# A change to a kernel

A Trainium2 kernel in raw Bass. Each change is traced through the code before it is run; then its result is given, and at the end why.

## The inputs

From the reference program:

~~~python
D_MODEL = 1024
BATCH = 1
SEQ = 256
DEPTH = 1
ROPE_THETA = 500000.0
NORM_EPS = 1e-6
BLOCK_Q = 128
MLA_HEADS = 8
MLA_NOPE_DIM = 64
MLA_ROPE_DIM = 32
MLA_QK_DIM = MLA_NOPE_DIM + MLA_ROPE_DIM
MLA_V_DIM = 64
MLA_Q_RANK = 384
MLA_KV_RANK = 256
MLA_WIDTH = MLA_HEADS * MLA_V_DIM
DIFF_HEADS = 4
DIFF_HEAD_DIM = 64
DIFF_V_DIM = 2 * DIFF_HEAD_DIM
DIFF_ROT_DIM = DIFF_HEAD_DIM // 4
DIFF_QK_WIDTH = DIFF_HEADS * 2 * DIFF_HEAD_DIM
DIFF_WIDTH = DIFF_HEADS * DIFF_V_DIM
N_BRANCHES = 2
IN_SIZES = (MLA_Q_RANK, MLA_KV_RANK, MLA_ROPE_DIM, DIFF_QK_WIDTH, DIFF_QK_WIDTH, DIFF_WIDTH, N_BRANCHES * D_MODEL)
IN_WIDTH = MLA_Q_RANK + MLA_KV_RANK + MLA_ROPE_DIM + 2 * DIFF_QK_WIDTH + DIFF_WIDTH + N_BRANCHES * D_MODEL
FFN_HIDDEN = ((-(-8 * D_MODEL // 3) + 255) // 256) * 256
GRID_W = 64
CTX_LEN = 256
D_MIX = D_MODEL
D_POOL = D_MIX // 2
POOL_WINDOWS = (2, 4, 8, 16)
POOL_GW = D_POOL // len(POOL_WINDOWS)
D_ATTN = D_MIX - D_POOL
NA_HEADS = 8
NA_KH_MAX = 8
def setup_inputs(seed=0):
    out = dict(first_inputs(seed))
    for name, value in second_inputs(seed + 1).items():
        if name != "x":
            out[name + "_2"] = value
    return out
def setup_inputs(seed=0):
    import zlib
    import numpy as np
    out = dict(_drawn_inputs(seed))
    spreads = {}
    factors = {'norm_mix_g': 2.706,
     'b_gate': 2.768,
     'mla_q_norm_g': 8.0,
     'mla_kv_norm_g': 8.0,
     'diff_lambda_k1': 8.0,
     'diff_lambda_q2': 8.0,
     'diff_subln_g': 5.108,
     'norm_ffn_g': 3.403,
     'ada_b_2': 4.395,
     'norm1_g_2': 4.705,
     'pool_scale_2': 2.796,
     'na_rpb_2': 8.0,
     'norm2_g_2': 8.6}
    for name, (base, spread) in spreads.items():
        noise = np.random.default_rng([zlib.crc32(name.encode()), seed]).standard_normal(out[name].shape)
        drawn = base * np.exp(spread * noise) if base else spread * noise
        out[name] = jnp.asarray(drawn.astype(out[name].dtype))
    for name, factor in factors.items():
        out[name] = (out[name] * factor).astype(out[name].dtype)
    return out
~~~

## The kernel

This version passes the check below. Parts that the changes do not touch are left out, as marked.

~~~python
import math
import numpy as np
import concourse.bass as bass
from concourse import mybir
from concourse.alu_op_type import AluOpType as ALU
F32 = mybir.dt.float32
F32R = mybir.dt.float32r
U32 = mybir.dt.uint32
I32 = mybir.dt.int32
BF16 = mybir.dt.bfloat16
ACT = mybir.ActivationFunctionType
AXX = mybir.AxisListType.X
P = 128
D = 1024
T = 256
NT = T // P
DC = D // P
# ... lines 18 to 46 left out
SLOT = 2 * BLOCK
POOL_SHARE = dict(lat=0, d=0, uq=0, ukv=0, gate=0, b_mla=0, b_diff=0, w_out=0, early=-4, early_G=1, ctx_in2=1, w_gate=0, w_up=0, down=0, wq=1)
AHEAD = 3
UNIT = 256
# ... lines 51 to 57 stand in the diff
OFF = dict(
    gates_T=0, dq=4096, dk=5120, dv=6144, lat=7168, qm=8512, kv=10048, km=12096, lat_hi=13632, lat_lo=14912,
    qm_T=16192, km_T=18240, dq_T=20288, dk_T=21312, o_mla=22336, o_diff=23360,
    xres=24384, xs=26432, score_bufs=26432, prob_T=28480, rope_tmp=29504, rope=30016, small=30304, posi=52288, turns=52296,
    oa_hi=7168, oa_lo=8192, ob_hi=9216, ob_lo=10240, merged=16192, merged_hi=12096, merged_lo=14144,
    c_rows=30688, ada_junk=(51520, 52344), ada_bufs=(0, 1024, 2048, 3072, 47104, 48128, 49152, 12288, 18432, 19456, 20480), ctx_junk=14336,
    ctx_hi=8192, ctx_lo=10240, zx=12288, zc=16384, q_T=18432, k_T=19456, kc_T=20480, attn=21504, pooled_T=22528,
    mix_hi=0, mix_lo=2048, g1row=5120, g2row=30720, band=6144, pool_w=23552, shifted=28480,
# ... lines 66 to 72 stand in the diff
    def __init__(self, sem, order=None):
        self.sem, self.count, self.fixed = sem, 0, order is not None
        self.number = {key: n + 1 for n, key in enumerate(order or ())}
    def at(self, *key):
        return self.sem, self.number[key]
    def inc(self, *key):
        self.count += 1
        if self.fixed:
            assert self.number[key] == self.count, (key, self.count)
        else:
            self.number[key] = self.count
        return self.sem, 1
# ... lines 85 to 87 left out
    def wait_ge(self, sem, value):
        if value > self.passed.get(id(sem), 0):
            self.eng.wait_ge(sem, value)
            self.passed[id(sem)] = value
# ... lines 92 to 98 left out
        self.key, self.src, self.kc, self.n, self.split = key, src, kc, n, split
N_UNITS = NKEYS * NKEYS // UNIT
N_FFN = FFN // UNIT
EARLY_BESIDE_SELECT = SELECT_ORDER.count("E")
EARLY = EARLY_BESIDE_SELECT + EARLY_BESIDE_G
HOT_BUFS = 2
N_WARM, LO_FIRST = 22, 2
N_FILL = 14
WIDE_ROWS, NARROW = 4, 4
# ... lines 108 to 114 stand in the diff
V_LAG = HID_BUFS - 1
N_LATE = N_UNITS - EARLY
UNIT_ORDER = [0] + [v for k in range(N_LATE) for v in (EARLY + k, *range(1 + k * (EARLY - 1) // N_LATE, 1 + (k + 1) * (EARLY - 1) // N_LATE))]
def ring_plan(a, parked_x, parked_g2):
# ... lines 119 to 128 left out
    def plain(key, src, kc, n, before=0):
# ... lines 130 to 165 left out
    for u in range(EARLY):
        panel(("uT", u), a["peer_uT"], D, UNIT * u, UNIT)
    for at in range(N_UNITS + V_LAG):
        if at < N_UNITS and UNIT_ORDER[at] >= EARLY:
            panel(("uT", UNIT_ORDER[at]), a["peer_uT"], D, UNIT * UNIT_ORDER[at], UNIT)
        if at >= V_LAG:
            rows_of(("v", at - V_LAG), a["peer_v"], UNIT * UNIT_ORDER[at - V_LAG])
    plain(("end_x",), parked_x.rearrange("(t p) d -> p t d", p=P), 2, D)
    plain(("end_g2",), parked_g2, 1, D)
    plain(("end_g",), a["final_g"].partition_broadcast(P), 1, D)
    return plan
# ... lines 177 to 183 stand in the diff
        yield "u", EARLY_BESIDE_SELECT + b // 2, b % 2
        if b == PICKS_FROM - 1:
            yield "picks", 0, 0
        while q * (n_blocks - G_FROM) < (b + 1 - G_FROM) * N_G:
            yield "G", q, 0
            q += 1
def attention_order(items, pieces):
    done = 0
    for i in range(items + 3):
        for what, n in (("scores", i), ("exp", i - 1), ("turn", i - 2), ("values", i - 3)):
            if 0 <= n < items:
                yield what, n
        while done < pieces and done * (items + 1) < (i + 1) * pieces:
# ... lines 197 to 207 left out
def build(nc, a, out, parked_x, parked_g2, parked_units):
    from contextlib import ExitStack
    ctx = ExitStack()
    with ctx:
        sem = lambda name: ctx.enter_context(nc.semaphore(name))
# ... lines 213 to 236 left out
        for i, b in enumerate(plan):
            if b.split:
# ... lines 239 to 241 left out
                if kind == "uT" and b.key[1] < EARLY:
                    kind = "early" if b.key[1] < EARLY_BESIDE_SELECT else "early_G"
# ... lines 244 to 264 left out
        use_of, n_used, idle_banks = {}, [0] * 8, list(range(8))
        def psum(*key):
            return banks[use_of[key][0]]
        def full(*key):
            b, n = use_of[key]
            return bank_full[b], n + 1
        def freed(*key):
            b, n = use_of[key]
            return bank_free[b], n + 1
        def fills(*key):
            return bank_full[use_of[key][0]], 1
        def gives(*key):
            return bank_free[use_of[key][0]], 1
# ... lines 278 to 282 left out
        squared = Events(sem("squared"))
        rms_done = Events(sem("rms_done"), pairs_of(("x",)) + [("lat", 0), ("lat", 1), ("lat", 2), ("lat", 3), ("od", 0)]
                          + pairs_of(("ffn", "ctx", "mid", "mix", "peer", "end")))
        x4 = Events(sem("x4"), [(t, h) for t in range(NT) for h in range(2)])
        mean_done = Events(sem("mean_done"))
        scaled = [Events(sem(f"scaled{t}"), pairs_of(("x", "ffn", "peer"), 2)) for t in range(NT)]
        ctx_scaled, mix_scaled = (Events(sem(n), [(t, h) for t in range(NT) for h in range(2)]) for n in ("ctx_scaled", "mix_scaled"))
        chunk_lo = Events(sem("chunk_lo"), pairs_of(SHIFTED, 4))
        normed = Events(sem("normed"), pairs_of(("end",)))
        hi_out = Events(sem("hi_out"))
        trig = Events(sem("trig"))
        angle = Events(sem("angle"), [("sin",), ("cos",)])
        lam_step = Events(sem("lam_step"), [("dots",), ("minus",)])
        lam_exp, silu_c = Events(sem("lam_exp")), Events(sem("silu_c"))
        lat_scaled = Events(sem("lat_scaled"), [(t, j) for t in range(NT) for j in range(2)])
        rope_done = Events(sem("rope_done"), pairs_of(("kpe", "dq", "dk", "qm")))
        km_nope = Events(sem("km_nope"), [(t,) for t in range(NT)])
        km_pe = Events(sem("km_pe"), [(t,) for t in range(NT)])
        att_max, att_exp, att_inv = (Events(sem(n), att_items) for n in ("att_max", "att_exp", "att_inv"))
        od_mixed = Events(sem("od_mixed"), [(h, qb) for h in range(DIFF_H) for qb in range(NT)])
        od_scaled = Events(sem("od_scaled"), [(t, h) for t in range(NT) for h in range(DIFF_H)])
        gate_open = Events(sem("gate_open"))
        unit_gelu = Events(sem("unit_gelu"), [(u,) for u in UNIT_ORDER if u >= EARLY])
        merged_sum, merged_lo = (Events(sem(n), [(j,) for j in range(4)]) for n in ("merged_sum", "merged_lo"))
        ada_done = Events(sem("ada_done"), ADA_STEPS)
        mod_done = Events(sem("mod_done"), [(n,) for n in ("csh1", "csc1", "sh1", "sc1", "g1", "sh2", "sc2", "g2")])
        hid_gated = Events(sem("hid_gated"), units[N_FFN:])
        hid_hi = Events(sem("hid_hi"))
        hid_lo = Events(sem("hid_lo"), units)
        best_done = Events(sem("best_done"))
        cand_done = Events(sem("cand_done"), [(h,) for h in range(PE_H)])
        places_eq = Events(sem("places_eq"))
        places_done = Events(sem("places_done"), [(h,) for h in range(PE_H - 1)])
        picked = Events(sem("picked"), [(h,) for h in range(PE_H)] + [("weight",)])
        top_exp, top_sub = Events(sem("top_exp")), Events(sem("top_sub"), [()])
        hot_eq, hot_hi, hot_done = (Events(sem(n), [(q,) for q in range(N_G)]) for n in ("hot_eq", "hot_hi", "hot_done"))
        G_hi = Events(sem("G_hi"), [(q, j0) for q in range(N_G) for j0 in range(0, TG, TG_BANK)])
        x_in = [sem(f"x{t}_in") for t in range(NT)]
        const_in, cols_in, pos_in, lam_in, subln_in, keys_in, band_in, pool_w_in, x_parked, g2_parked, out_stored = (
            sem(n) for n in ("const_in", "cols_in", "pos_in", "lam_in", "subln_in", "keys_in", "band_in", "pool_w_in",
                             "x_parked", "g2_parked", "out_stored"))
        c_in = sem("c_in")
# ... lines 325 to 331 stand in the diff
        xres, posi = place("xres", NT * D), place("posi", NT, I32)
        n_stat = [0]
        def stat_col(n=1):
            o = n_stat[0]
# ... lines 336 to 362 left out
        act_T = Pair(by_chunk(act_words[:, 0:DC * T]), by_chunk(act_words[:, DC * T:2 * DC * T]))
# ... lines 364 to 389 left out
        for key, n in ADA_POINTS:
# ... lines 391 to 395 left out
        for m in range(N_ADA):
            use = min(block for step, block in ada_block.items() if step[0] == m)
# ... lines 398 to 434 left out
        early_buf = [place(f"early{i}", 512, F32, o) for i, o in enumerate(OFF["early"])]
# ... lines 436 to 461 left out
        CAUSAL_ORDER = list(attention_order(N_CAUSAL, 14))
        NA_ORDER = list(attention_order(N_NA, 10))
# ... lines 464 to 466 left out
        def tensor_program(e):
            pe = Waits(e)
            def take(*key, among=range(8)):
                b = next(b for b in idle_banks if b in among)
                idle_banks.remove(b)
                use_of[key] = (b, n_used[b])
                n_used[b] += 1
                if n_used[b] > 1:
                    pe.wait_ge(bank_free[b], n_used[b] - 1)
                return banks[b]
            def give(*key):
                idle_banks.append(use_of[key][0])
            def norm_turns(stage, chunks=range(DC // 2)):
                for c2 in chunks:
                    bank = take("norm", stage, c2)
# ... lines 482 to 491 left out
            def token_panel(key, x, ready, by_token=False):
                first_i, last_i = span[key][0], span[key][-1]
                n = plan[first_i].n
                opened = [take(key, t) for t in range(NT)]
                k0 = 0
                for i in span[key]:
                    hi, lo, kb = cut_of(i, "hi"), cut_of(i, "lo"), plan[i].kc
                    for tiles in ((0,), (1,)) if by_token and i == last_i else (range(NT),):
                        pe.wait_ge(*hi_of(i))
                        for t in tiles:
                            for k in range(kb):
                                pe.wait_ge(*ready[k0 + k])
# ... lines 504 to 518 left out
            def feature_panel(key, x, ready, among=range(8)):
                first_i, last_i = span[key][0], span[key][-1]
                bank = take(key, among=among)
                k0 = 0
                for i in span[key]:
                    hi, lo, kb = cut_of(i, "hi"), cut_of(i, "lo"), plan[i].kc
                    pe.wait_ge(*hi_of(i))
                    for j in range(2):
                        for k in range(kb):
                            pe.wait_ge(*ready[k0 + k])
                            for part in (x.hi, x.lo):
                                e.matmul(bank[:, j * T:(j + 1) * T], hi[:, k, j * P:(j + 1) * P], part[:, k0 + k, :],
                                         start=i == first_i and j == 0 and k == 0 and part is x.hi, stop=False, skip_group_check=True)
                    pe.wait_ge(*lo_of(i))
                    for j in range(2):
                        for k in range(kb):
                            ins = e.matmul(bank[:, j * T:(j + 1) * T], lo[:, k, j * P:(j + 1) * P], x.hi[:, k0 + k, :],
                                           start=False, stop=i == last_i and j == 1 and k == kb - 1, skip_group_check=True)
                    k0 += kb
                    if i < last_i:
                        ins.then_inc(*frees(i))
                        yield
# ... lines 541 to 549 stand in the diff
                    first, last = i == span[key][0], i == span[key][-1]
                    pe.wait_ge(*hi_of(i))
                    for j in range(2):
                        for k in range(kb):
                            pe.wait_ge(*ready[k0 + k])
                            e.matmul(bank[j][:, :].rearrange("p (w t) -> p w t", w=2), hi[:, k, j * P:(j + 1) * P], act_both[:, k0 + k],
                                     start=first and k == 0, stop=False, skip_group_check=True)
                    pe.wait_ge(*lo_of(i))
                    for j in range(2):
                        for k in range(kb):
                            ins = e.matmul(bank[j][:, 0:T], lo[:, k, j * P:(j + 1) * P], act_T.hi[:, k0 + k, :],
                                           start=False, stop=last and k == kb - 1, skip_group_check=True)
                        if last:
                            ins.then_inc(*fills(key, j))
                    k0 += kb
                    if not last:
                        ins.then_inc(*frees(i))
                        yield
                release[span[key][-1]] = [full(key, 1)]
                for j in range(2):
                    give(key, j)
# ... lines 571 to 599 left out
            def head_turns(name, src, dst_blocks, *after):
                for i0 in range(0, len(dst_blocks), 2):
                    bank = take(name, i0)
# ... lines 603 to 609 left out
            bank = take("warm")
# ... lines 611 to 617 left out
            for j in range(2):
                whole(token_panel(("lat", j), act_T, xn))
            for j in range(3):
                whole(token_panel(("d", j), act_T, xn))
                if j == 1:
                    for c in range(5):
                        bank = take("latT", c)
# ... lines 625 to 634 left out
            for j in range(2):
                whole(feature_panel(("gate", j), act_T, xn))
# ... lines 637 to 692 left out
            for i in range(N_FILL // 2):
                ins = e.matmul(bank[:, :].rearrange("p (c t) -> p c t", c=2), rounded[:, 0, 0:P], rounded[:, 2:4, :], start=True, stop=True)
                if i >= N_FILL // 2 - 2:
                    ins.then_inc(*(fills("fill") if i == N_FILL // 2 - 2 else gives("fill")))
# ... lines 697 to 750 left out
            def pooled_weights(g):
                bank2 = take("pool_w", g)
# ... lines 753 to 756 left out
            def beside_na():
                for i, _ in enumerate(token_panel(("in2", 0), act_T, hx)):
                    yield
                    if i == 2:
                        bank = take("fill2")
                        for n in range(4):
                            ins = e.matmul(bank[:, :].rearrange("p (c t) -> p c t", c=2), act_T.hi[:, 0, 0:P], act_T.hi[:, 2:4, :], start=True, stop=True)
                            if n >= 2:
                                ins.then_inc(*(fills("fill2") if n == 2 else gives("fill2")))
# ... lines 766 to 775 left out
            for what, i in NA_ORDER:
                h, qb, lo = i // NT, i % NT, i // NT % 2 * 64
                if what == "scores":
                    q = q_T[lo:lo + 64, h // 2, qb * P:(qb + 1) * P]
                    for part, kk in enumerate((k_T, kc_T)):
                        bank = take("na", "scores", i, part)
# ... lines 782 to 787 left out
                elif what == "turn":
                    bank = take("na", "turn", i)
# ... lines 790 to 794 left out
                elif what == "values":
                    bank = take("na", "values", i)
# ... lines 797 to 806 left out
                elif what == "beside":
# ... lines 808 to 810 left out
            for j in range(2):
                whole(token_panel(("w_out2", j), act_T, mix_in, j == 1))
            gate_row("g2")
            norm_turns("peer")
            h2 = act_chunks("peer")
            take("numbers")
            def key_scores(h):
                bank = take("s", h)
# ... lines 819 to 827 left out
            for what in SELECT_ORDER:
                if what == "H":
                    panel = feature_panel(("wq", n_h), act_T, h2)
# ... lines 831 to 837 left out
                elif what == "E":
                    panel = feature_panel(("uT", n_e), act_T, h2)
                    next(panel)
                    if n_e == 0:
                        key_scores(PE_H - 1)
# ... lines 843 to 853 stand in the diff
                        bank = take("picks", t, among=G_banks)
                        pe.wait_ge(*picked.at(PE_H - 1))
                        pe.wait_ge(*picked.at("weight"))
                        for w, src in enumerate((pick[:, 2 * t + 1], pick[:, 2 * t], weight[:, t])):
# ... lines 858 to 860 left out
                else:
                    h = hot[n % HOT_BUFS]
                    for j0 in range(0, TG, TG_BANK):
                        bank = take("G", n, j0, among=G_banks)
# ... lines 865 to 867 left out
                        ins.then_inc(*fills("G", n, j0))
                        give("G", n, j0)
            give("numbers")
            for at in range(N_UNITS + V_LAG):
                if at < N_UNITS and UNIT_ORDER[at] >= EARLY:
                    whole(unit_panel(UNIT_ORDER[at], h2))
                if at >= V_LAG:
                    v = at - V_LAG
                    if v == 0:
                        for b in range(4):
                            take("peer_acc", b)
                    rows_onto("peer_acc", ("v", v), ("peer", v), v == 0, v == N_UNITS - 1)
        hid_used = {}
        def scalar_program(e):
# ... lines 882 to 884 left out
            def hi_until(key, n=None, ahead=AHEAD):
                end = min(span[key][-1 if n is None else n] + ahead, len(plan) - 1)
                while done_hi[0] <= end:
# ... lines 888 to 891 left out
                    if plan[i].split:
                        act.wait_ge(*in_slot(i))
                        e.activation(flat_of(i, "hi"), flat_of(i, "raw"), ACT.Copy).then_inc(hi_done[i % R], 1)
            def norm_scale(stage, src, ready, xs_free):
                total, _, r = rms[stage, 0]
                for w in (*ready, *xs_free):
# ... lines 898 to 901 left out
                for h in range(2):
                    c = slice(h * 512, (h + 1) * 512)
                    e.activation(xs[:, 0, c], src[:, 0, c], ACT.Copy, scale=r).then_inc(*scaled[0].inc(stage, h))
            def half_squares(stage, h, ready, xs_free=()):
                for w in (ready, *xs_free):
# ... lines 907 to 909 left out
            def scale_halves(stage):
                act.wait_ge(*rms_done.at(stage, 0))
                act.wait_ge(*squared.at(stage, 1))
                for h in range(2):
                    c = slice(h * 512, (h + 1) * 512)
                    e.activation(xs[:, 0, c], xr[:, 0, c], ACT.Copy, scale=rms[stage, 0][2]).then_inc(*scaled[0].inc(stage, h))
            def norm_out(stage, gain, shift=None, gain_ready=(), chunks=range(DC // 2)):
                for c2 in chunks:
# ... lines 918 to 921 left out
                    if shift is None:
                        for j in range(2):
                            c = 2 * c2 + j
                            ins = e.activation(act_T.hi[:, c, :], bank[:, j * T:(j + 1) * T], ACT.Copy, scale=gain[:, c:c + 1])
                        ins.then_inc(*hi_out.inc("norm", stage, c2))
                    else:
# ... lines 928 to 933 left out
                        ins.then_inc(*gives("norm", stage, c2))
            def copy_out(dst, src, *key):
                act.wait_ge(*full(*key))
                e.activation(dst, src, ACT.Copy).then_inc(*gives(*key))
# ... lines 938 to 942 left out
            def pair_out(name, i0, dst):
                act.wait_ge(*full(name, i0))
                e.activation(dst.hi, by_chunk(psum(name, i0)[:, :]), ACT.Copy).then_inc(*hi_out.inc(name, i0))
# ... lines 946 to 964 left out
            for j, dst in enumerate((dq, dk, dv)):
# ... lines 966 to 973 left out
                if j == 1:
                    for c in range(5):
                        act.wait_ge(*full("latT", c))
                        g = cols[:, COLS["q_norm_g"][0] + c:COLS["q_norm_g"][0] + c + 1]
                        e.activation(lat_T.hi[:, c, :], psum("latT", c)[:, 0:T], ACT.Copy, scale=g).then_inc(*hi_out.inc("latT", c))
# ... lines 979 to 1002 left out
            for what, i in CAUSAL_ORDER:
# ... lines 1004 to 1012 left out
                elif what == "values":
# ... lines 1014 to 1023 left out
                    e.activation(dst, psum("causal", "values", i)[:, it["part"]], ACT.Copy, scale=inv_of[i % 4]).then_inc(*gives("causal", "values", i))
# ... lines 1025 to 1036 left out
            for j in range(4):
                hi_until(("b_diff", j))
                act.wait_ge(*merged_sum.at(j))
                e.activation(merged_T.hi[:, 2 * j:2 * j + 2, :], merged[:, 2 * j:2 * j + 2, :], ACT.Copy).then_inc(*hi_out.inc("merged", j))
# ... lines 1041 to 1047 left out
            for u in range(N_FFN + 1):
                if u < N_FFN:
# ... lines 1050 to 1054 left out
                    e.activation(hid_raw[i], by_chunk(psum(("w_gate", u))[:, :]), ACT.Silu).then_inc(*gives(("w_gate", u)))
# ... lines 1056 to 1059 left out
                    e.activation(hid_pair[i].hi, hid_raw[i], ACT.Copy).then_inc(*hid_hi.inc("ffn", u))
# ... lines 1061 to 1068 left out
                if u == CTX_UNIT:
                    for t in range(NT):
                        act.wait_ge(*rms_done.at("ctx", t))
                        act.wait_ge(*squared.at("ctx", t))
                        for h in range(2):
                            c = slice(h * 512, (h + 1) * 512)
                            e.activation(xs[:, t, c], xs[:, t, c], ACT.Copy, scale=rms["ctx", t][2]).then_inc(*ctx_scaled.inc(t, h))
# ... lines 1076 to 1091 left out
            for t in range(NT):
                act.wait_ge(*rms_done.at("mix", t))
                for h in range(2):
                    c = slice(h * 512, (h + 1) * 512)
                    e.activation(xs[:, t, c], xr[:, t, c], ACT.Copy, scale=rms["mix", t][2]).then_inc(*mix_scaled.inc(t, h))
# ... lines 1097 to 1113 left out
            def beside_na():
# ... lines 1115 to 1120 left out
                for g in range(5):
                    if g < 4 and g % 2 == 0:
                        copy_out(pooled_T[:, g, :], psum("pool", g)[:, 0:T], "pool", g)
                    if g >= 1:
                        act.wait_ge(*full("pool_w", g - 1))
                        e.activation(act_T.hi[:, g - 1, :], psum("pool_w", g - 1)[:, 0:T], ACT.Copy, scale=col("pool_scale", g - 1)).then_inc(*hi_out.inc("pool_w", g - 1))
# ... lines 1127 to 1129 left out
            for what, i in NA_ORDER:
                h, qb, lo = i // NT, i % NT, i // NT % 2 * 64
                buf = sb_ring[i % 4]
                if what == "scores":
# ... lines 1134 to 1136 left out
                    e.activation(buf[:, T:2 * T], psum("na", "scores", i, 1)[:, 0:T], ACT.Copy, scale=NA_SCALE).then_inc(*gives("na", "scores", i, 1))
                    if h % 2 and qb == NT - 1:
                        let_go.add(span["bias", h // 2][0])
                elif what == "exp":
                    act.wait_ge(*att_max.at("na", i))
                    e.activation(buf, buf, ACT.Exp, bias=nmax_of[i % 4], accum_out=tot_of[i % 4]).then_inc(*att_exp.inc("na", i))
                elif what == "turn" and i % 2 == 0:
# ... lines 1144 to 1146 left out
                elif what == "values":
                    act.wait_ge(*att_inv.at("na", i))
                    act.wait_ge(*full("na", "values", i))
                    e.activation(attn[:, qb, h * 64:(h + 1) * 64], psum("na", "values", i)[:, lo:lo + 64], ACT.Copy, scale=inv_of[i % 4]).then_inc(*gives("na", "values", i))
                elif what == "beside":
                    next(beside, None)
            for i0 in (0, 2):
                pair_out("mixa", i0, act_T.part(4 + i0, 2))
# ... lines 1155 to 1160 left out
            def early_out(u):
                b, nth = early_slot(u)
                act.wait_ge(early_stored[b], 16 * nth)
                act.wait_ge(*full(("uT", u)))
                e.activation(by_chunk(early_buf[b]), by_chunk(psum(("uT", u))[:, :]), ACT.Gelu).then_inc(*gives(("uT", u)))
                act.wait_ge(*freed(("uT", u)))
                e.dma_start(parked_units[u], early_buf[b]).then_inc(early_stored[b], 16)
            n_h = n_e = 0
            for what in SELECT_ORDER:
# ... lines 1170 to 1174 left out
                elif what == "E":
                    hi_until(("uT", n_e))
                    if n_e == EARLY_BESIDE_SELECT - 1:
                        act.wait_ge(*top_sub.at())
                        e.activation(topv, topv, ACT.Exp).then_inc(*top_exp.inc())
                    early_out(n_e)
                    n_e += 1
            def G_rounded(q):
                if q == 0:
                    for b in range(3):
                        act.wait_ge(early_stored[b], 16 * len(range(b, EARLY_BESIDE_SELECT, 3)))
                    act.wait_ge(x_parked, 16)
                    act.wait_ge(g2_parked, 16)
                    act.wait_ge(*freed("picks", 1))
                for j0 in range(0, TG, TG_BANK):
# ... lines 1190 to 1195 stand in the diff
                    hi_until(("uT", order[at][1]), order[at][2], 1)
                elif at < len(order) and order[at][0] == "G":
                    q = order[at][1]
                    if q >= HOT_BUFS:
                        G_rounded(q - HOT_BUFS)
                    act.wait_ge(*hot_eq.at(q))
                    for j in range(TG_ACT):
# ... lines 1203 to 1212 stand in the diff
            for at in range(N_UNITS + V_LAG):
                if at < N_UNITS:
                    i, u = at % HID_BUFS, UNIT_ORDER[at]
                    if u >= EARLY:
                        hi_until(("uT", u))
                        for j in range(2):
                            act.wait_ge(*freed(("uT", u), j))
                        e.activation(hid_raw[i], hid_raw[i], ACT.Gelu).then_inc(*unit_gelu.inc(u))
                    act.wait_ge(*hid_gated.at("peer", at))
                    e.activation(hid_pair[i].hi, hid_raw[i], ACT.Copy).then_inc(*hid_hi.inc("peer", at))
# ... lines 1223 to 1234 left out
        def vector_program(e):
# ... lines 1236 to 1251 left out
            def take_ada(*key):
                for m, name, c in ada_at.get(key, ()):
                    b, nth, _ = ada_slot(m)
# ... lines 1255 to 1257 left out
                    dve.wait_ge(ada_in[b], 16 * (nth + 1))
                    dve.wait_ge(ada_done.sem, max(n - 2, 0))
                    e.tensor_tensor_reduce(ada_junk[n % 2], ada_bufs[b], c_rows[:, row], 1.0, 0.0, ALU.mult, ALU.add,
                                           mcol[name][:, c:c + 1]).then_inc(*ada_done.inc(m, name, c))
            def mod_columns(name):
                part = (PARTS_C if name in PARTS_C else PARTS_X).index(name)
                dve.wait_ge(*ada_done.at(*[s for s in ADA_STEPS if s[1] == name][-1]))
                ins = e.tensor_tensor(mcol[name], mcol[name], col("ada_b", part * DC, DC), ALU.add)
                if "sc" in name:
                    own(ins)
                    ins = e.scalar_tensor_tensor(mcol[name], mcol[name], 1.0, col("norm2_g" if name == "sc2" else "norm1_g", 0, DC), ALU.add, ALU.mult)
                ins.then_inc(*mod_done.inc(name))
            def mean_of(stage, t, width):
                total, mean, _ = rms[stage, t]
                e.tensor_scalar(mean, total, 1.0 / width, EPS, ALU.mult, ALU.add).then_inc(*mean_done.inc(stage, t))
            def squares(stage, t, src, junk):
                own(e.tensor_tensor_reduce(junk, src, src, 1.0, 0.0, ALU.mult, ALU.add, rms[stage, t][0]))
            def norm_scale(stage, src, ready, xs_free):
                for w in (*ready, *xs_free):
# ... lines 1277 to 1286 left out
            def half_squares(stage, h, ready, xs_free=()):
                for w in (ready, *xs_free):
                    dve.wait_ge(*w)
                c = slice(h * 512, (h + 1) * 512)
                own(e.tensor_tensor_reduce(xs[:, 1, c], xr[:, 1, c], xr[:, 1, c], 1.0, 0.0, ALU.mult, ALU.add,
                                           rms[stage, 1][0] if h else first_half[stage, 1]))
            def first_mean(stage, t):
                a = first_half[stage, t]
                own(e.tensor_scalar(a, a, 1.0 / D, EPS, ALU.mult, ALU.add))
            def whole_mean(stage, t):
                total, mean, _ = rms[stage, t]
                e.scalar_tensor_tensor(mean, total, 1.0 / D, first_half[stage, t], ALU.mult, ALU.add).then_inc(*mean_done.inc(stage, t))
            def norm_halves(stage, ready):
# ... lines 1300 to 1311 left out
            def norm_lo(stage, gain=None, dst=None, chunks=range(DC // 2)):
                dst = act_T if dst is None else dst
                for c2 in chunks:
                    if gain is not None:
# ... lines 1316 to 1319 left out
                        ins.then_inc(*gives("norm", stage, c2))
# ... lines 1321 to 1326 left out
            def copy_out(dst, src, *key):
                dve.wait_ge(*full(*key))
                e.tensor_copy(dst, src).then_inc(*gives(*key))
# ... lines 1330 to 1333 left out
            def pair_lo(name, i0, dst):
                dve.wait_ge(*hi_out.at(name, i0))
                e.tensor_tensor(dst.lo, by_chunk(psum(name, i0)[:, :]), dst.hi.bitcast(F32), ALU.subtract).then_inc(*gives(name, i0))
# ... lines 1337 to 1346 left out
            e.memset(red, 0).then_inc(*gives("warm"))
# ... lines 1348 to 1389 left out
            for j, dst in enumerate((dq, dk, dv)):
# ... lines 1391 to 1404 left out
                if j == 1:
                    for c in range(5):
                        dve.wait_ge(*hi_out.at("latT", c))
                        g = cols[:, COLS["q_norm_g"][0] + c:COLS["q_norm_g"][0] + c + 1]
                        e.scalar_tensor_tensor(lat_T.lo[:, c, :], psum("latT", c)[:, 0:T], g, lat_T.hi[:, c, :].bitcast(F32), ALU.mult, ALU.subtract).then_inc(*gives("latT", c))
# ... lines 1410 to 1444 left out
            for what, i in CAUSAL_ORDER:
                it = causal[min(i, N_CAUSAL - 1)]
                buf = sb_ring[i % 4][:, 0:it["n"]]
                if what == "scores":
                    dve.wait_ge(*(full("causal", "turn", i - 4) if i >= 4 else full("norm", "x", DC // 2 - 1)))
                    dve.wait_ge(*full("causal", "scores", i))
                    e.scalar_tensor_tensor(buf, psum("causal", "scores", i)[:, 0:it["n"]], it["scale"], mask[:, 2 * P - it["n"]:2 * P], ALU.mult, ALU.add).then_inc(*gives("causal", "scores", i))
# ... lines 1452 to 1460 left out
                elif what == "values" and it["comp"] == 1:
# ... lines 1462 to 1464 left out
                    e.scalar_tensor_tensor(it["dst"], o2_buf[(h * NT + qb) % 2], lam_neg, it["dst"], ALU.mult, ALU.add).then_inc(*od_mixed.inc(h, qb))
# ... lines 1466 to 1481 left out
            for j in range(4):
# ... lines 1483 to 1488 left out
                e.tensor_tensor(merged[:, 2 * j:2 * j + 2, :], by_chunk(psum(("b_mla", j))[:, :]), gates_T[:, 2 * j:2 * j + 2, :], ALU.mult).then_inc(*gives(("b_mla", j)))
            for j in range(4):
# ... lines 1491 to 1494 left out
                e.tensor_tensor(gb, by_chunk(psum(("b_diff", j))[:, :]), gb, ALU.mult).then_inc(*gives(("b_diff", j)))
                dve.wait_ge(*freed(("b_diff", j)))
                dve.wait_ge(*freed(("b_mla", j)))
                e.tensor_tensor(m, m, gb, ALU.add).then_inc(*merged_sum.inc(j))
                dve.wait_ge(*hi_out.at("merged", j))
                e.tensor_tensor(to.lo, m, to.hi.bitcast(F32), ALU.subtract).then_inc(*merged_lo.inc(j))
            for j in range(2):
                lo_until(("w_out", j), None, AHEAD if j == 0 else 1)
                for t in range(NT):
                    v = xr[:, t, 512 * j:512 * (j + 1)]
                    dve.wait_ge(*full(("w_out", j), t))
                    e.tensor_tensor(v, psum(("w_out", j), t)[:, :], v, ALU.add).then_inc(*gives(("w_out", j), t))
# ... lines 1507 to 1517 left out
            for u in range(N_FFN + 1):
                if u < N_FFN:
# ... lines 1520 to 1527 left out
                    e.tensor_tensor(hid_raw[i], by_chunk(psum(("w_up", u))[:, :]), hid_raw[i], ALU.mult).then_inc(*gives(("w_up", u)))
# ... lines 1529 to 1542 left out
            for t in range(NT):
                for h in range(2):
                    bank = psum("ffn_acc", 2 * h + t)[:, :]
                    dve.wait_ge(*full("ffn_acc", 2 * h + t))
                    e.tensor_tensor(bank, bank, xr[:, t, h * 512:(h + 1) * 512], ALU.add).then_inc(*x4.inc(t, h))
# ... lines 1548 to 1555 left out
            for t in range(NT):
                dve.wait_ge(*rms_done.at("mid", t))
                for h in range(2):
                    c = slice(h * 512, (h + 1) * 512)
                    dve.wait_ge(*x4.at(t, h))
                    e.scalar_tensor_tensor(xr[:, t, c], psum("ffn_acc", 2 * h + t)[:, :], rms["mid", t][2], mid_g[:, c], ALU.mult, ALU.mult).then_inc(*gives("ffn_acc", 2 * h + t))
# ... lines 1562 to 1588 left out
            def beside_na():
# ... lines 1590 to 1597 left out
                for g in range(5):
                    if g < 4 and g % 2:
                        copy_out(pooled_T[:, g, :], psum("pool", g)[:, 0:T], "pool", g)
                    if g >= 1:
                        dve.wait_ge(*hi_out.at("pool_w", g - 1))
                        e.scalar_tensor_tensor(act_T.lo[:, g - 1, :], psum("pool_w", g - 1)[:, 0:T], col("pool_scale", g - 1), act_T.hi[:, g - 1, :].bitcast(F32), ALU.mult, ALU.subtract).then_inc(*gives("pool_w", g - 1))
                    yield
            beside = beside_na()
            for what, i in NA_ORDER:
                h, qb = i // NT, i % NT
                buf = sb_ring[i % 4]
                if what == "scores":
# ... lines 1610 to 1615 left out
                    e.scalar_tensor_tensor(buf[:, 0:T], psum("na", "scores", i, 0)[:, 0:T], NA_SCALE, cut_of(blk, "full")[:, 0, o:o + T], ALU.mult, ALU.add).then_inc(*gives("na", "scores", i, 0))
# ... lines 1617 to 1637 left out
            for j in range(2):
                lo_until(("w_out2", j), None, AHEAD if j == 0 else 1)
                c = slice(512 * j, 512 * (j + 1))
                for t in range(NT):
# ... lines 1642 to 1646 left out
                    e.tensor_tensor(xr[:, t, c], bank, xr[:, t, c], ALU.add).then_inc(*gives(("w_out2", j), t))
# ... lines 1648 to 1668 left out
            b, n = use_of["numbers",]
# ... lines 1670 to 1678 left out
            def best_keys(h):
# ... lines 1680 to 1682 left out
                e.tensor_tensor(i12f[:, h], i12[:, h], nought.unsqueeze(1).to_broadcast([P, TW, TOPK]), ALU.add)
            def best_pairs(h):
# ... lines 1685 to 1691 left out
                own(e.scalar_tensor_tensor(row, ab[:, h, :, 1, :], float(WIDE_ROWS - N_WIDE // NARROW), ab[:, h, :, 0, :], ALU.add, ALU.max))
                e.scalar_tensor_tensor(in_row[:, 0], row, -float(TOPK), ti, ALU.mult, ALU.add)
                own(e.scalar_tensor_tensor(in_row[:, 1], row, -float(NARROW), ti, ALU.mult, ALU.add))
                own(e.scalar_tensor_tensor(place_in, in_row[:, 1], float(NARROW * WIDE_ROWS - N_WIDE), in_row[:, 0], ALU.add, ALU.max))
# ... lines 1696 to 1702 left out
            def sum_places(h):
                if h < PE_H - 1:
                    dve.wait_ge(*places_done.at(h))
                e.tensor_reduce(pick[:, :, h, :], eq[:, h % 2], AXX, ALU.add).then_inc(*picked.inc(h))
            n_h = n_d = n_e = 0
            for what in SELECT_ORDER:
# ... lines 1709 to 1711 left out
                elif what == "E":
                    lo_until(("uT", n_e))
# ... lines 1714 to 1729 left out
            own(e.tensor_reduce(total16, topv, AXX, ALU.add))
# ... lines 1731 to 1735 left out
            def hot_equal(q):
                h = hot[q % HOT_BUFS]
                if q >= HOT_BUFS:
                    dve.wait_ge(*full("G", q - HOT_BUFS, TG - TG_BANK))
# ... lines 1740 to 1748 left out
                e.tensor_tensor(rows, rows.bitcast(F32), w_lo_row[:, q * TG:(q + 1) * TG].unsqueeze(2).to_broadcast([P, TG, P]), ALU.mult).then_inc(*hot_done.inc(q))
            def G_sum(q):
                for j0 in range(0, TG, TG_BANK):
# ... lines 1752 to 1761 stand in the diff
                        e.tensor_copy(pT[:, 0:2, c], bank[:, 0:2 * P].rearrange("p (w t) -> p w t", w=2))
                        own(e.tensor_copy(w_hi[:, c], bank[:, 2 * P:3 * P]))
                        e.tensor_tensor(w_lo_row[:, c], bank[:, 2 * P:3 * P], w_hi[:, c].bitcast(F32), ALU.subtract).then_inc(*gives("picks", t))
# ... lines 1765 to 1775 stand in the diff
            e.tensor_copy(best[:, 0:1], iota_p[:, 0:1]).then_inc(*gives("numbers"))
            n_loaded = [0] * HID_BUFS
            for at in range(N_UNITS + V_LAG):
                if at < N_UNITS:
                    i, u = at % HID_BUFS, UNIT_ORDER[at]
                    if u >= EARLY:
                        lo_until(("uT", u))
                        if at >= HID_BUFS:
                            dve.wait_ge(*hid_used["peer", at - HID_BUFS])
                        for j in range(2):
                            bank, h = psum(("uT", u), j), hid_raw[i][:, j, :]
                            dve.wait_ge(*full(("uT", u), j))
                            own(e.tensor_copy(h, bank[:, T:2 * T]))
                            e.tensor_tensor(h, bank[:, 0:T], h, ALU.add).then_inc(*gives(("uT", u), j))
# ... lines 1790 to 1793 left out
                    dve.wait_ge(*freed("G", N_G - 1, TG - TG_BANK))
# ... lines 1795 to 1801 left out
            for t in range(NT):
                for half_ in range(2):
# ... lines 1804 to 1806 left out
                    e.tensor_tensor(end_x[:, t, c], bank, end_x[:, t, c], ALU.add).then_inc(*gives("peer_acc", 2 * half_ + t))
# ... lines 1808 to 1811 left out
            own(e.tensor_tensor_reduce(end_tmp[:, 1, 512:D], end_x[:, 1, 512:D], end_x[:, 1, 512:D], 1.0, 0.0, ALU.mult, ALU.add, total))
# ... lines 1813 to 1819 left out
        def pool_program(e):
# ... lines 1821 to 1838 left out
            def rope(name, v, c0, heads, stride, half_n, f0, *ready):
                for w in ready:
                    pool.wait_ge(*w)
                pool.wait_ge(*trig.at("cos"))
                for t in range(NT):
# ... lines 1844 to 1856 left out
                    e.tensor_tensor(x2, tm[2], tm[3], ALU.add).then_inc(*rope_done.inc(name, t))
# ... lines 1858 to 1969 left out
            for what, n, b in expert_matrix_order():
                if what == "u":
                    lo_until(("uT", n), b)
            for at in range(N_UNITS + V_LAG):
                if at < N_UNITS and UNIT_ORDER[at] >= EARLY:
                    lo_until(("uT", UNIT_ORDER[at]))
# ... lines 1976 to 1979 left out
        def sync_program(e):
            sp = Waits(e)
            n_loaded = [0]
            def load_until(key, n=None):
                end = min(span[key][-1 if n is None else n] + AHEAD, len(plan) - 1)
                while n_loaded[0] <= end:
# ... lines 1986 to 1999 left out
                    for m in ada_loads.get(i, ()):
                        slot, nth, before = ada_slot(m)
# ... lines 2002 to 2018 left out
            for what in SELECT_ORDER:
                if what == "E":
                    load_until(("uT", n_e))
# ... lines 2022 to 2030 left out
            for what, n, b in expert_matrix_order():
                if what == "u":
                    load_until(("uT", n), b)
            sp.wait_ge(x_parked, 16)
            sp.wait_ge(g2_parked, 16)
            def load_hid(at):
                i, u = at % HID_BUFS, UNIT_ORDER[at]
                sp.wait_ge(*(hid_used["peer", at - HID_BUFS] if at >= HID_BUFS else full("G", N_G - (1 if at else 2), TG - TG_BANK)))
                b, nth = early_slot(u)
                sp.wait_ge(early_stored[b], 16 * (nth + 1))
                e.dma_start(hid_raw[i], parked_units[u].rearrange("p (c t) -> p c t", t=T)).then_inc(hid_in[i], 16)
            load_hid(0)
            for at in range(N_UNITS + V_LAG):
                if at < N_UNITS and UNIT_ORDER[at] >= EARLY:
                    load_until(("uT", UNIT_ORDER[at]))
# ... lines 2046 to 2048 left out
                if at + 1 < N_UNITS and UNIT_ORDER[at + 1] < EARLY:
                    load_hid(at + 1)
            load_until(("end_g",))
        with nc.Block() as block:
            block.tensor(tensor_program)
            block.scalar(scalar_program)
# ... lines 2055 to 2060 stand in the diff
    c[:, K_ONES:K_ONES + P] = 1
    c[:, K_IOTA:K_IOTA + P] = np.arange(P)
    c[:, K_MASK + P:K_MASK + 2 * P] = np.where(np.arange(P)[None, :] <= np.arange(P)[:, None], 0, MASKED)
    for o, half, rot in ((0, HALF_M, ROPE), (HALF_M, HALF_D, DIFF_ROT)):
# ... lines 2065 to 2086 left out
def kernel(**inputs):
    import concourse.bacc as bacc
    from concourse.bass_utils import run_bass_kernel_spmd
    v = {k: np.asarray(x) for k, x in inputs.items()}
# ... lines 2091 to 2110 left out
    arrays = {k: np.ascontiguousarray(x) for k, x in arrays.items()}
    nc = bacc.Bacc("TRN2", target_bir_lowering=False, num_devices=1)
    aps = {k: nc.dram_tensor(k, x.shape, mybir.dt.from_np(x.dtype), kind="ExternalInput").ap() for k, x in arrays.items()}
# ... lines 2114 to 2116 left out
    parked_units = nc.dram_tensor("parked_units", (EARLY, P, 2 * T), F32, kind="Internal").ap()
    build(nc, aps, out, parked_x, parked_g2, parked_units)
    r = run_bass_kernel_spmd(nc, [arrays], core_ids=[0])
    return r.results[0]["y"].reshape(1, T, D)
~~~

## The check

Each version is built for the chip and then run in the instruction-level simulator with its race detector on. The run must end, and the outputs must be finite and agree with the reference within bounds. A version can fail by a data race, a semaphore race, a deadlock, NaN or inf, wrong values, a read of memory that it has not written, or a refusal by the build. The simulator fills memory that was never written with NaN and refuses most reads of bytes that still belong to an earlier tile.

## Change 1, to the kernel above

~~~diff
--- before.py
+++ after.py
@@ -51,7 +51,7 @@
 HID_BUFS = 3
 FFN_ADA_BUFS, LATE_ADA_BUFS = (0, 1, 2, 3, 7, 8, 9, 10), (0, 1, 2, 3, 4, 5, 6)
 SELECT_ORDER = "HDHHDHHDHHDHEDEEDEEDEEDEEDEE"
-EARLY_BESIDE_G = 38
+EARLY_BESIDE_G = 46
 CTX_UNIT = 8
 G_WORDS = NKEYS * T
 SBUF_BASE = 16512
@@ -66,7 +66,7 @@
     warm=16192,
     s=0, cand=4096, pq_T=8192, eq=12288, s_work=14336, cand_work=14848, v12=18432, i12=18944, i12f=19456, abf=19968, keys_T=20480,
     topv=15360, topi=15616, ab=15872, pick=16384, weight=16896,
-    early=(22528, 23040, 23552, 52288),
+    early=(22528, 23040, 23552, 52288, 50304),
     G=0, act_hi=32768, act_lo=34816, ring=36864, hid=36864 + 5 * 2048, const=50176, cols=50840, mod=50968, stat=51024, pick_T=51520, in_row=52864,
 )
 class Events:
@@ -108,7 +108,7 @@
 assert (WIDE_ROWS + 1) * (NARROW + 1) > TOPK
 N_WIDE = WIDE_ROWS * TOPK
 N_CAND = N_WIDE + (TOPK - WIDE_ROWS) * NARROW
-GELU_LATER = 4
+COPY_LATER, SUM_LATER, GELU_LATER = 5, 6, 7
 TG, TG_ACT, TG_BANK = 4, 2, 2
 N_G = T // TG
 PICKS_FROM, G_FROM = 5, 8
@@ -177,7 +177,7 @@
 def early_slot(u):
     if u < EARLY_BESIDE_SELECT:
         return u % 3, u // 3
-    return 3, u - EARLY_BESIDE_SELECT
+    return 3 + (u - EARLY_BESIDE_SELECT) % 2, (u - EARLY_BESIDE_SELECT) // 2
 def expert_matrix_order():
     n_blocks, q = 2 * EARLY_BESIDE_G, 0
     for b in range(n_blocks):
@@ -325,7 +325,8 @@
         ada_in = [sem(f"ada{i}_in") for i in range(len(OFF["ada_bufs"]))]
         warm_set = Events(sem("warm_set"), [()])
         ctx_in, mid_g_in = sem("ctx_in"), sem("mid_g_in")
-        early_stored = [sem(f"early{i}_stored") for i in range(4)]
+        early_stored = [sem(f"early{i}_stored") for i in range(5)]
+        early_left = Events(sem("early_left"), [(u, j) for u in range(EARLY_BESIDE_SELECT, EARLY) for j in range(2)])
         hid_in = [sem(f"hid{i}_in") for i in range(HID_BUFS)]
         act_self, dve_self, pool_self = (Events(sem(f"{n}_self")) for n in ("act", "dve", "pool"))
         const, cols, stat, pick_T = place("const", N_CONST), place("cols", N_COLS), place("stat", 490), place("pick_T", 3 * T)
@@ -541,9 +542,9 @@
                 ins.then_inc(*fills(key))
                 release[last_i] = [full(key)]
                 give(key)
-            def unit_panel(u, ready):
+            def unit_panel(u, ready, among=range(8)):
                 key = ("uT", u)
-                bank = [take(key, j) for j in range(2)]
+                bank = [take(key, j, among=among) for j in range(2)]
                 k0 = 0
                 for i in span[key]:
                     hi, lo, kb = cut_of(i, "hi"), cut_of(i, "lo"), plan[i].kc
@@ -843,11 +844,11 @@
                     whole(panel)
                     n_e += 1
             early_panel = None
-            u_banks, G_banks = idle_banks[0:3], idle_banks[3:7]
+            u_banks, G_banks = idle_banks[0:4], idle_banks[4:7]
             for what, n, b in expert_matrix_order():
                 if what == "u":
                     if b == 0:
-                        early_panel = feature_panel(("uT", n), act_T, h2, u_banks)
+                        early_panel = unit_panel(n, h2, u_banks)
                     next(early_panel, None)
                 elif what == "picks":
                     for t in range(NT):
@@ -1190,6 +1191,19 @@
                     t0 = q * TG + j0
                     act.wait_ge(*full("G", q, j0))
                     e.activation(Gv[:, :, t0:t0 + TG_BANK], psum("G", q, j0)[:, :].rearrange("p (t w i) -> p w i t", t=TG_BANK, w=2)[:, 0], ACT.Copy).then_inc(*G_hi.inc(q, j0))
+            def early_halves(u):
+                b, nth = early_slot(u)
+                act.wait_ge(early_stored[b], 16 * nth)
+                for j in range(2):
+                    act.wait_ge(*full(("uT", u), j))
+                    e.activation(early_buf[b][:, j * T:(j + 1) * T], psum(("uT", u), j)[:, T:2 * T], ACT.Copy).then_inc(*early_left.inc(u, j))
+            def early_gelu(u):
+                b, nth = early_slot(u)
+                for j in range(2):
+                    act.wait_ge(*freed(("uT", u), j))
+                e.activation(early_buf[b], early_buf[b], ACT.Gelu).then_inc(*act_self.inc())
+                act.wait_ge(*act_self.at())
+                e.dma_start(parked_units[u], early_buf[b]).then_inc(early_stored[b], 16)
             order = list(expert_matrix_order())
             for at in range(len(order) + GELU_LATER):
                 if at < len(order) and order[at][0] == "u":
@@ -1203,10 +1217,11 @@
                         h = hot[q % HOT_BUFS][:, j]
                         ins = e.activation(h[:, 1, :], h[:, 2, :].bitcast(F32), ACT.Copy, scale=w_hi[:, q * TG + j:q * TG + j + 1].bitcast(F32))
                     ins.then_inc(*hot_hi.inc(q))
-                if at >= GELU_LATER:
-                    what, n, b = order[at - GELU_LATER]
-                    if what == "u" and b == 1:
-                        early_out(n)
+                for later, do in ((COPY_LATER, early_halves), (GELU_LATER, early_gelu)):
+                    if 0 <= at - later < len(order):
+                        what, n, b = order[at - later]
+                        if what == "u" and b == 1:
+                            do(n)
             G_rounded(N_G - 2)
             hi_until(("uT", UNIT_ORDER[1]), None, 0)
             G_rounded(N_G - 1)
@@ -1752,10 +1767,18 @@
                     v = Gv[:, :, q * TG + j0:q * TG + j0 + TG_BANK]
                     dve.wait_ge(*G_hi.at(q, j0))
                     e.tensor_tensor(v, psum("G", q, j0)[:, :].rearrange("p (t w i) -> p w i t", t=TG_BANK, w=2)[:, 1], v, ALU.add).then_inc(*gives("G", q, j0))
-            for what, n, b in expert_matrix_order():
+            def early_sum(u):
+                for j in range(2):
+                    v = early_buf[early_slot(u)[0]][:, j * T:(j + 1) * T]
+                    dve.wait_ge(*early_left.at(u, j))
+                    e.tensor_tensor(v, psum(("uT", u), j)[:, 0:T], v, ALU.add).then_inc(*gives(("uT", u), j))
+            order = list(expert_matrix_order())
+            for at in range(len(order) + SUM_LATER):
+                what, n, b = order[at] if at < len(order) else ("", 0, 0)
                 if what == "u":
                     lo_until(("uT", n), b, 1)
                 elif what == "picks":
+                    early_sum(EARLY_BESIDE_SELECT)
                     for t in range(NT):
                         c, bank = slice(t * P, (t + 1) * P), psum("picks", t)
                         dve.wait_ge(*full("picks", t))
@@ -1765,11 +1788,15 @@
                     for t in range(NT):
                         dve.wait_ge(*freed("picks", t))
                     own(e.tensor_copy(w_hi_row, w_hi.bitcast(F32).rearrange("p (q j) -> p q j", j=TG)[:, :, TG_ACT:TG]))
-                else:
+                elif what == "G":
                     hot_equal(n)
                     if n >= HOT_BUFS:
                         G_sum(n - HOT_BUFS)
                     hot_left(n)
+                if at >= SUM_LATER:
+                    what, n, b = order[at - SUM_LATER]
+                    if what == "u" and b == 1 and n > EARLY_BESIDE_SELECT:
+                        early_sum(n)
             G_sum(N_G - 2)
             lo_until(("uT", UNIT_ORDER[1]), None, 0)
             G_sum(N_G - 1)
@@ -2055,6 +2082,9 @@
             block.vector(vector_program)
             block.gpsimd(pool_program)
             block.sync(sync_program)
+        for k,(b,n) in use_of.items():
+            if b in (6,) and 83<=n<=88 or b==0 and 63<=n<=66: print(k,b,n)
+        print(list(expert_matrix_order())[:24])
 def constants():
     c = np.zeros((P, N_CONST), np.float32)
     c[:, K_IDENT:K_IDENT + P] = np.eye(P)
~~~

### Trace

1. The diff, hunk by hunk.
- `EARLY_BESIDE_G` goes from 38 to 46.
- `OFF["early"]` gains word offset 50304 (50816 excluded).
- `GELU_LATER` becomes lags 5, 6 and 7.
- `early_slot` alternates buffers 3 and 4.
- `early_stored` has five semaphores; `early_left` is new.
- `unit_panel` takes `among`; the banks split 4 and 3 instead of 3 and 4.
- Early units beside G use `unit_panel`, two banks each.
- ACT gets `early_halves` and `early_gelu`; DVE gets `early_sum`, called once inside `picks`.
- Two prints follow the block.

2. Counts. `SELECT_ORDER` holds 11 "E", so EARLY = 57. N_UNITS = 128·128/256 = 64 (128 from `[P, TG, P]` rows and TG·N_G = T), N_LATE = 7. `UNIT_ORDER` is 1 + 7·(1 + 8) = 64 entries, each unit once, and `UNIT_ORDER[1]` = 57. `parked_units` is sized by EARLY. n_blocks = 92, and the G test is `q·84 < (b−7)·64`: q=0 at b=8, q=1 at 9, q=2 at 10, q=3 at 11, none at 12, q=4 at 13, and all 64 by b=91. The order has indices u0–u4 at 0–4, picks at 5, u5–u8 at 6–9, then G0 10, u9 11, G1 12, u10 13, G2 14, u11 15, G3 16, u12 17.

3. Space of buffer 4. `const=50176` runs to `cols=50840`, 664 words. The words 50304 to 50815 are const columns 128 to 639. The tables written are identity 128, ones, iota, mask 256 and frequency columns; with one 128-wide block each for ones and iota plus 24 frequency columns they total 664. If identity is first, the buffer covers ones, iota and mask. The K_ numbers are left out, as are some readers. Is iota still read beside G? The visible late reader is `iota_p[:, 0:1]`, whose read gives back the PSUM bank "numbers", held since before selection. The mask is used in `CAUSAL_ORDER`, finished long before. Nothing printed reads the covered columns later.

4. Could ACT write buffer 4 before DVE finishes selection? Its first write is `early_halves(12)` at ACT index 8, after `full(("uT",12),j)`. PE fills that only after `lo_of` of its blocks. Which blocks' lo halves DVE makes is left out, though DVE calls `lo_until(("uT", n), b, 1)` only inside its loop, after selection. So a DVE share in unit 12's second block would supply the order.

5. New operands. `early_halves` copies bank columns T:2T to SBUF with ACT. `early_sum` adds one PSUM operand, columns 0:T, to the SBUF half. The Trainium skill's PSUM page permits one PSUM tensor input on VectorE; this is one. Moving operand `act_both[:, k0 + k]` has 2·256 = 512 columns, one full bank. Start is set at `first and k == 0` per bank, each bank holding one group, and the lo matmuls accumulate into 0:T. The sum of the halves equals the three products the old panel summed.

6. Do ACT and DVE meet in one bank? DVE waits `early_left.at(u, j)`, incremented by the ACT copy out of that same bank. While ACT reads bank j=1, DVE reads j=0, a different bank. PE retakes a bank only after `gives(("uT", u), j)` from DVE. The PSUM page's collision rule per bank × quadrant is respected.

7. Buffer reuse. `early_gelu` waits both `freed`, writes, waits on its own `act_self`, and then issues the store. The next user of that buffer, two units later, waits `early_stored[b]` ≥ 16·nth: unit 11 has nth 0, unit 13 has 16, unit 56 is slot 4, nth 22, 352. Each semaphore has one store in flight. `load_hid` uses the same `early_slot`, so it waits 16·(nth+1). `early_left.inc` follows its list, u rising and then j.

8. Does the first part deadlock? PE at u4 needs unit 11's banks. Picks on DVE (index 5) needs PE's picks, which lie behind u4, so a sum at index 7 would be a cycle. The line `early_sum(EARLY_BESIDE_SELECT)` runs first in the branch. It waits for ACT index 6, whose `hi_until` reaches block 6. The ring is 5·2048 words, so with BLOCK 1024 there are five slots; block 6 replaces block 1, already finished. ACT then copies, DVE sums, PE continues. The later sum skips unit 11 through `n > EARLY_BESIDE_SELECT`.

9. Unit 12: b=1 at index 3, ACT copy at 8, sum at 9, Gelu at 10. PE stalls at u6 (index 7). DVE by index 9 needs at most block 9, replacing block 4, which PE completed. Tightest general case with no G between: unit blocks 2m, 2m+1; PE stalls at 2m+4, and DVE at +6 needs at most block 2m+8, replacing 2m+3. PE has finished that. It just fits. ACT at +7 wants block 2m+9, which replaces 2m+4, but the sum at +6 has freed PE by then.

10. Three G banks: G(n)'s second take reuses the first bank of G(n−1), freed by `G_sum(n-1)` in DVE's G(n+1) entry. That entry first runs `hot_equal(n+1)`, which waits `full("G", n-1, ...)`, already filled. G0/G1/G2: PE stalls in G1's second bank at index 12; DVE reaches index 14, ACT runs `G_rounded(0)`, DVE `G_sum(0)` frees it. Units summed on the way have b=1 at index 8 or below, filled earlier.

11. G and unit stalls together: unit 13 (b=1 at 6) is summed at 12; PE waits at u8, index 9. DVE at 10 and 12 does `hot_equal(0)` and `hot_equal(1)`, which wait for no G result because q < HOT_BUFS. Unit 15 is summed at 17; G3 at 16 needs G1 full, before PE's stall at u12, index 17. A G at +6 or earlier needs a G at least four places back, before any stall.

12. Across ACT and DVE: ACT at k waits DVE's start of k (`hot_eq`) and sums to k−1; DVE at k waits ACT copies to k−1 (at picks, the copy at index 6, see step 8), G rounding at the start of k, ahead of ACT's wait for `hot_eq`, and then `hot_hi` of k. There is no ring of waits.

13. Last trip: G63 follows u91, so every unit is filled. The tails run 7 on ACT and 6 on DVE, then `G_rounded(62)`, `G_sum(62)` frees G63's second bank, and both finish G63. The late loop has seven panels; `load_hid(at+1)` waits `hid_used` of `at-2`, produced by PE's step `at`, whose rows are loaded before.

14. The prints alter no instruction.

15. No printed line leads to a failure. The riskiest access is buffer 4 over the constants, with the PSUM copy of iota held by "numbers" as the closing visible line; the hidden K_ layout and readers leave some doubt. Next is the ring margin of step 9, closed by block 2m+3's release. The forecast is a pass.

Verdict before the run: it passes the check (chance of passing: 72 in 100).

### Result

The version deadlocked.

~~~text
DeadlockException: Deadlock detected!
simulate(): machine quiescent with 61 timeline(s) still parked — deadlock:
  core 0 I-11702: parked on SemWait { wait: SyncWait { sync_type: semaphore, id: 125, ant_name: Some("bank5_full"), wait_mode: sem_ge_imm, wait_value: Some(64), wait_reg: None }, receive_overhead_ns: 8 }
  core 0 I-14910: parked on SemWait { wait: SyncWait { sync_type: semaphore, id: 214, ant_name: Some("early_left"), wait_mode: sem_ge_imm, wait_value: Some(91), wait_reg: None }, receive_overhead_ns: 7 }
  core 0 I-15928: parked on SemWait { wait: SyncWait { sync_type: semaphore, id: 106, ant_name: Some("hi1_done"), wait_mode: sem_ge_imm, wait_value: Some(58), wait_reg: None }, receive_overhead_ns: 35 }
[cut]
~~~

## Trying a fix

`early_left` 91 is `(56, 0)`, so DVE stands in `early_sum(56)`. ACT issues that count in `early_halves(56)`; `bank5_full` 64 is likely its wait for unit 56, and `hi1_done` 58 likely Pool's. PE's line is cut. Since 63·84 < 83·64, `G63` follows `b` = 90 and precedes `b` = 91, contrary to step 13. With three `G_banks`, its second take needs the first bank of G62. `G_sum(N_G - 2)` frees that bank only after DVE's tail, whose `early_sum(56)` needs the block behind `G63`: a ring, set off by the lagged loops and three banks. Rounding and summing G62 must precede the last sum and copy. Starting both tails with them keeps the bank split and lags.

~~~diff
--- before.py
+++ after.py
@@ -1207,4 +1207,6 @@
             order = list(expert_matrix_order())
             for at in range(len(order) + GELU_LATER):
+                if at == len(order):
+                    G_rounded(N_G - 2)
                 if at < len(order) and order[at][0] == "u":
                     hi_until(("uT", order[at][1]), order[at][2], 1)
@@ -1223,5 +1225,4 @@
                         if what == "u" and b == 1:
                             do(n)
-            G_rounded(N_G - 2)
             hi_until(("uT", UNIT_ORDER[1]), None, 0)
             G_rounded(N_G - 1)
@@ -1775,4 +1776,6 @@
             order = list(expert_matrix_order())
             for at in range(len(order) + SUM_LATER):
+                if at == len(order):
+                    G_sum(N_G - 2)
                 what, n, b = order[at] if at < len(order) else ("", 0, 0)
                 if what == "u":
@@ -1798,5 +1801,4 @@
                     if what == "u" and b == 1 and n > EARLY_BESIDE_SELECT:
                         early_sum(n)
-            G_sum(N_G - 2)
             lo_until(("uT", UNIT_ORDER[1]), None, 0)
             G_sum(N_G - 1)
~~~

At index 157 G62 is full, because DVE's entry to G63 has freed G61's banks; the same trip frees unit 54's, which unit 56 takes. ACT rounds G62 and DVE sums it, so PE passes G63 and fills unit 56 before index 161 asks for it. `G_hi` still counts 62 before 63, and each semaphore keeps its order. The remaining risk is what the deadlock hid: the constants under buffer 4, or the late phase. A pass is more likely than not. Chance of passing: 83 in 100.

The patched version passed the check.

The pass confirms that releasing G62's bank ahead of the delayed work cures the fault; buffer 4 and the bank split stay. The patched version was not run on a chip. The "must precede" holds while G keeps three banks. The readings marked likely rest on cut or left-out lines. Nothing is undone, but G62's rounding and sum now stand before the tail's work in both queues. Neither engine's move was tested alone.

## Why change 1 failed

A bank that the last G takes again has to be released, in the queues that release it, ahead of any work there that waits for a block behind that G. This comes from the program's own semaphore waits and in-order queues, so a chip would hang as well (not run). In the original kernel `G_rounded` also followed the last unit's `early_out`, but four banks let G63 reuse G61's, freed at G63's own entry.

The trace in hindsight. Step 13 went wrong: "G63 follows u91, so every unit is filled." The end of the order was never computed. Step 2 had the right formula and the bound "all 64 by b=91" but did not ask at which b the last G falls: it is b=90, ahead of the block that completes unit 56.

Step 10 already held the other half: the bank that the second take of G(n) needs is freed by `G_sum(n-1)`, run "in DVE's G(n+1) entry". For n = 63 there is no G64 entry to carry that release. Step 13 stated the sequence of the tails on both engines, yet took unit 56 as already full.

Step 11 works from the first trips, and step 12 weighs ACT against DVE alone; its "There is no ring of waits" does not cover the ring through TensorE at the tail. Step 15's "No printed line leads to a failure" falls with step 13: the printed order, bank split and loop ends give the ring. The doubt in step 3 about buffer 4 was not the fault, and the patched version keeps that buffer.

To carry over. When a change takes a bank from a rotation or delays work past the end of a shared order, compute the order's last entries and run the tail by hand, checking that each bank release normally done by the next entry comes before the delayed work that needs the stalled producer.
